# A change to a kernel

A Trainium2 kernel in Tile. Each change is traced through the code before it is run; then its result is given, and at the end why.

## The inputs

From the reference program:

~~~python
D_MODEL = 1024
BATCH = 1
SEQ = 1024
DEPTH = 1
CHUNK = 64
NORM_EPS = 1e-6
BRANCH_WIDTH = D_MODEL // 2
N_BRANCH = 3
GLA_HEADS = 4
GLA_DK = BRANCH_WIDTH // GLA_HEADS
GLA_DV = BRANCH_WIDTH // GLA_HEADS
GLA_RANK = 16
GLA_GATE_NORM = 16.0
S5_GROUP_CH = 16
S5_GROUPS = BRANCH_WIDTH // S5_GROUP_CH
S5_STATE = 64
S5_WIDTH = S5_GROUPS * S5_GROUP_CH
ML_HEADS = 4
ML_DH = BRANCH_WIDTH // ML_HEADS
ML_CONV = 4
D_FF = 2816
FFN_CONV = 3
GLA_QK = GLA_HEADS * GLA_DK
GLA_V = GLA_HEADS * GLA_DV
ML_W = ML_HEADS * ML_DH
IN_SPLITS = (GLA_QK, GLA_QK, GLA_V, GLA_RANK, GLA_V, S5_WIDTH,
             ML_W, ML_W, ML_W, ML_HEADS, ML_HEADS, ML_W, N_BRANCH * D_MODEL)
D_IN = sum(IN_SPLITS)
SPLIT_POINTS = tuple(int(v) for v in np.cumsum(IN_SPLITS)[:-1])
kernel_name = "hybrid_gla_s5_mlstm_convffn"
~~~

The reference program's inputs, by name, type and shape:

~~~text
x: float32 [1, 1024, 1024]
norm_mix_pre: float32 [1, 1024]
norm_mix_post: float32 [1, 1024]
norm_ffn_pre: float32 [1, 1024]
norm_ffn_post: float32 [1, 1024]
w_in: float32 [1, 1024, 7704]
gla_w_gk: float32 [1, 16, 512]
gla_b_gk: float32 [1, 512]
gla_norm: float32 [1, 128]
gla_w_proj: float32 [1, 512, 1024]
s5_a_re: float32 [1, 32, 64]
s5_a_im: float32 [1, 32, 64]
s5_log_dt: float32 [1, 32]
s5_b_re: float32 [1, 32, 64, 16]
s5_b_im: float32 [1, 32, 64, 16]
s5_c_re: float32 [1, 32, 16, 64]
s5_c_im: float32 [1, 32, 16, 64]
s5_d: float32 [1, 32, 16]
s5_w_glu: float32 [1, 512, 512]
s5_b_glu: float32 [1, 512]
s5_w_proj: float32 [1, 512, 1024]
ml_conv_w: float32 [1, 4, 1024]
ml_conv_b: float32 [1, 1024]
ml_b_i: float32 [1, 4]
ml_b_f: float32 [1, 4]
ml_w_proj: float32 [1, 512, 1024]
w_out: float32 [1, 1024, 1024]
ffn_w_up: float32 [1, 1024, 2816]
ffn_w_gate: float32 [1, 1024, 2816]
ffn_conv_w: float32 [1, 3, 2816]
ffn_conv_b: float32 [1, 2816]
ffn_w_down: float32 [1, 2816, 1024]
~~~

## The kernel

This version passes the check below. Parts that the changes do not touch are left out, as marked.

~~~python
import math
from contextlib import ExitStack
import concourse.bass as bass
import concourse.tile as tile
from concourse import mybir
from concourse._compat import with_exitstack
from concourse.masks import make_identity
F32 = mybir.dt.float32
F32R = mybir.dt.float32r
I32 = mybir.dt.int32
AF = mybir.ActivationFunctionType
ALU = mybir.AluOpType
AX = mybir.AxisListType
PSUM = bass.MemoryType.PSUM
DRAM = bass.MemoryType.DRAM
S = 1024
D = 1024
W = 512
RAW = 1
H = 4
DH = 128
DFF = 2816
NF = DFF // 128
EPS = 1e-6
C_Q, C_K, C_V, C_LR, C_R, C_SU = 0, 512, 1024, 1536, 1552, 2064
C_MQ, C_MK, C_MV, C_MI, C_MF, C_MO, C_G = 2576, 3088, 3600, 4112, 4116, 4120, 4632
@with_exitstack
def hybrid_layer(ctx: ExitStack, tc: tile.TileContext, a, out, dbg=None):
    nc = tc.nc
    pe, dve, act, pool, sync = nc.tensor, nc.vector, nc.scalar, nc.gpsimd, nc.sync
    const = ctx.enter_context(tc.tile_pool(name="const", bufs=1))
    wpool = ctx.enter_context(tc.tile_pool(name="w", bufs=2))
    small = ctx.enter_context(tc.tile_pool(name="small", bufs=4))
    ps2 = ctx.enter_context(tc.tile_pool(name="ps2", bufs=2, space=PSUM))
    ps1 = ctx.enter_context(tc.tile_pool(name="ps1", bufs=1, space=PSUM))
    dram = ctx.enter_context(tc.tile_pool(name="dram", bufs=1, space=DRAM))
    def big():
        return ps2.tile([128, 2, 512], F32, tag="z", name="z")
    def bank(shape):
        return ps1.tile(shape, F32, tag="m", name="m", bufs=3)
    wide = [False]
    def bank2(shape):
        if wide[0]:
            return bank(shape)
        return ps1.tile(shape, F32, tag="q", name="q", bufs=1)
    ident = const.tile([128, 128], F32, name="ident")
    make_identity(nc, ident)
    neghalf = const.tile([128, 8], F32, name="neghalf")
    pool.memset(neghalf, -0.5)
    warm = small.tile([128, 8], F32, tag="rd", name="warm")
    act.activation(warm, neghalf, AF.Square)
    pow_ins = []
    def rstd_of(ssq, n, width):
        r = small.tile([128, n], F32, tag="rstd", name="rstd")
        pool.tensor_scalar(r, ssq, 1.0 / width, EPS, op0=ALU.mult, op1=ALU.add)
        pow_ins.append(pool.tensor_tensor(r, r, neghalf[:, 0:n], op=ALU.pow))
        return r
    def after(first, then):
        tc.add_manual_dep(then.ins, first.ins.name,
                          mybir.DependencyInfo(mybir.DependencyClass.NoSync, mybir.DependencyReason.DATA),
                          reason="order")
    chain = [False]
    tail = {}
    def ordered(eng, ins):
        if chain[0]:
            if eng in tail:
                after(tail[eng], ins)
            tail[eng] = ins
        return ins
    since = []
    def split(hi, lo, src):
        made = (ordered("act", act.copy(hi, src)),
                ordered("dve", dve.tensor_tensor(lo, src, hi.bitcast(F32), op=ALU.subtract)))
        free_.update(i.ins.name for i in made)
        for first, then in zip(since, made):
            after(first, then)
        return made
    def load_w(srcs, rows, cols, late=None, keep=None):
        raw = wpool.tile([128, rows, cols], F32, tag="raw", name="raw", bufs=RAW)
        hi, lo = keep or [wpool.tile([128, rows, cols], F32R, tag=q, name=q) for q in ("hi", "lo")]
        for dst, src in srcs(raw):
            sync.dma_start(dst, src)
        if late is None:
            for k in range(0, rows, rows // 2):
                ks = slice(k, k + rows // 2)
                split(hi[:, ks, :], lo[:, ks, :], raw[:, ks, :])
        else:
            late.append((hi, lo, raw))
        return hi, lo
    def col_tiles(w, cols):
        n = len(cols)
        return load_w(
            lambda raw: [
                (raw[:, :, i * 128:(i + 1) * 128],
                 w[:, c:c + 128].rearrange("(k p) c -> p k c", p=128))
                for i, c in enumerate(cols)
            ],
            w.shape[0] // 128, n * 128)
    def wide_tile(w, c0, n):
        return load_w(lambda raw: [(raw, w[:, c0:c0 + n].rearrange("(k p) c -> p k c", p=128))],
                      w.shape[0] // 128, n)
    def chan_major(wt, i, xh, xl, ps=None, ns=(0, 1)):
# ... lines 103 to 115 left out
    def note(first=None):
        traced = nc.cur_bb.bb.instructions
        bound, work = set(), 0.0
        for ins in traced[seen[0]:]:
# ... lines 120 to 124 left out
            if first is not None and e not in bound and e in newest:
                bound.add(e)
                tc.add_manual_dep(ins, newest[e],
# ... lines 128 to 133 left out
    def resume(turn_):
        note()
        try:
            wait = next(turn_[1])
        except StopIteration:
            turns.remove(turn_)
            wait = 0.0
        now[0] += note(turn_)
        turn_[0] = now[0] + wait
    def spawn(gen, wait=0.0):
        turns.append([now[0] + wait, gen])
        return turns[-1]
    def tick(us):
        now[0] += us
        due = sorted((t for t in turns if t[0] <= now[0]), key=lambda t: t[0])
        for t in due[:2]:
            resume(t)
    def finish_turn(turn_):
        while any(t is turn_ for t in turns):
            resume(turn_)
    def flat(ps):
        return ps.rearrange("p a b -> p (a b)")
    MVB = 0
    v_dram = [dram.tile([8, 128, W], F32, name=f"v{b}") for b in range(2)]
    su_dram = dram.tile([8, 128, W], F32, name="su")
    su_rows = su_dram.rearrange("i p c -> (i p) c").rearrange("(b j) c -> b j c", j=8)
    y_dram = [dram.tile([128, S], F32, name=f"y{j}") for j in range(4)]
    o_dram = [[dram.tile([128, S], F32, name=f"o{b}_{j}") for j in range(H)] for b in range(3)]
    x1_dram = [dram.tile([128, D], F32, name=f"x1_{i}") for i in range(8)]
    ustack, phase1 = ExitStack(), ExitStack()
    up = ustack.enter_context(tc.tile_pool(name="u", bufs=1, reuse_waits="tile"))
    uk = [tuple(up.tile([128, 4, S], F32R, name=f"u{kh}{q}") for q in "hl") for kh in range(2)]
    evp = phase1.enter_context(tc.tile_pool(name="ev", bufs=2))
    s5p = phase1.enter_context(tc.tile_pool(name="s5", bufs=1))
    mc = phase1.enter_context(tc.tile_pool(name="mc", bufs=1))
    gp = phase1.enter_context(tc.tile_pool(name="g", bufs=14))
    def g(shape, dt=F32):
        return gp.tile(shape, dt, tag="g", name="g")
    def q4(shape):
        return s5p.tile(shape, F32, tag="q4", name="q4", bufs=8)
    def u_hi(k, n):
        return uk[k // 4][0][:, k % 4, n * 512:(n + 1) * 512]
    def u_lo(k, n):
        return uk[k // 4][1][:, k % 4, n * 512:(n + 1) * 512]
    w_in = a["w_in"][0]
    def transpose_split(src, hi_of, lo_of, first=None):
        for hf in range(2):
            ps = bank([128, 4, 128])
            for k in range(4):
                ins = pe.transpose(ps[:, k, :], src[:, (hf * 4 + k) * 128:(hf * 4 + k + 1) * 128], ident)
                if first is not None:
                    after(first, ins)
            made = split(hi_of(hf), lo_of(hf), ps)
        return made
    def tok_mm(wt, i, lhs, put, c0, to=None, mid=None):
        hi, lo = wt
        ps = big()[:, 0, 0:hi.shape[2]] if to is None else to([128, hi.shape[2]])
        for k in range(8):
            for p, (l, r) in enumerate(((0, hi), (1, hi), (0, lo))):
                pe.matmul(ps, lhs(l, k, i), r[:, k, :],
                          start=(k == 0 and p == 0), stop=(k == 7 and p == 2))
            if k == 3:
                tick(1.45)
                if mid:
                    mid()
        put(i, c0, ps)
        tick(1.45)
    def tok_lhs(l, k, i):
        return uk[k // 4][l][:, k % 4, i * 128:(i + 1) * 128]
    def put_dram(dst):
        def put(i, c0, ps):
            n = min(ps.shape[1], W - c0)
            t = evp.tile([128, n], F32, tag="ev", name="ev")
            ordered("act", act.copy(t, ps[:, 0:n]))
            sync.dma_start(dst[i, :, c0:c0 + n], t)
            if n < ps.shape[1]:
                ordered("act", act.copy(lif[:, i, :], ps[:, n:]))
        return put
    lif = mc.tile([128, 8, 24], F32, name="lif")
    VN = 268
    def load_x(i):
        xt = g([128, D])
        for hf in range(2):
            c = slice(hf * 512, (hf + 1) * 512)
            sync.dma_start(xt[:, c], a["x"][0, i * 128:(i + 1) * 128, c])
        return xt
    ones = mc.tile([128, 128], F32, name="ones")
    pool.memset(ones, 1.0)
    row = g([1, D])
    sync.dma_start(row, a["norm_mix_pre"])
    xts = [load_x(0)]
    hi0, lo0 = (wpool.tile([128, 8, VN], F32R, tag=q, name=q) for q in ("hi", "lo"))
    hi1, lo1 = (wpool.tile([128, 8, VN], F32R, tag=q, name=q) for q in ("hi", "lo"))
    raw0 = wpool.tile([128, 8, VN], F32, tag="raw", name="raw", bufs=RAW)
    raw1 = {}
    def load_v(k):
        sync.dma_start(raw0[:, k:k + 2, :],
                       w_in[k * 128:(k + 2) * 128, C_V:C_V + VN].rearrange("(k p) c -> p k c", p=128))
    def load_v1(k):
        raw1[k] = g([128, 2, VN])
        rows_ = slice(k * 128, (k + 2) * 128)
        sync.dma_start(raw1[k][:, :, 0:260], w_in[rows_, C_V + VN:C_V + VN + 260].rearrange("(k p) c -> p k c", p=128))
        return sync.dma_start(raw1[k][:, :, 260:268], w_in[rows_, C_MI:C_MI + 8].rearrange("(k p) c -> p k c", p=128))
    load_v(0)
    load_v(2)
    xts.append(load_x(1))
    load_v(4)
    load_v(6)
    xts.append(load_x(2))
    for k in range(0, 8, 2):
        early_load = load_v1(k)
    xts.append(load_x(3))
    gps = big()
    for hf in range(2):
        pe.matmul(gps[:, hf, :], ones[0:1, :], row[0:1, hf * 512:(hf + 1) * 512], start=True, stop=True)
    gain = [gps.rearrange("p a b -> p (a b)")]
    xns, ssqs = [], []
    def square(i):
        if 0 < i < 5:
            xts.append(load_x(i + 3))
        xns.append(g([128, D]))
        ssq = small.tile([128, 1], F32, tag="ssq", name="ssq")
        ordered("act", act.activation(xns[i], xts[i], AF.Square, accum_out=ssq))
        ssqs.append(rstd_of(ssq, 1, D))
    def scale(i, parts=1):
        n = D // parts
        for p in range(parts):
            c = slice(p * n, (p + 1) * n)
            ordered("dve", dve.scalar_tensor_tensor(out=xns[i][:, c], in0=xts[i][:, c], scalar=ssqs[i][:, 0:1],
                                                    in1=gain[0][:, c], op0=ALU.mult, op1=ALU.mult))
    def turned(i):
        t = slice(i * 128, (i + 1) * 128)
        transpose_split(xns[i], lambda hf: uk[hf][0][:, :, t], lambda hf: uk[hf][1][:, :, t])
    def chunk0(k):
        split(hi0[:, k:k + 2, :], lo0[:, k:k + 2, :], raw0[:, k:k + 2, :])
    def chunk1(k):
        split(hi1[:, k:k + 2, :], lo1[:, k:k + 2, :], raw1[k])
    def value(w, i, c0, mid=None):
        tok_mm(w, i, tok_lhs, put_dram(v_dram[0]), c0, mid=mid)
    chain[0] = True
    square(0)
    scale(0, 2)
    chunk0(0)
    turned(0)
    chunk0(2)
    square(1)
    chunk0(4)
    scale(1)
    chunk0(6)
    square(2)
    copied = g([128, D])
    ordered("act", act.copy(copied, gain[0]))
    gain[0] = copied
    value((hi0, lo0), 0, 0, lambda: turned(1))
    scale(2)
    square(3)
    for i in range(1, 10):
# ... lines 291 to 295 left out
        if i + 2 < 8:
            scale(i + 2)
        if i + 3 < 8:
            square(i + 3)
# ... lines 300 to 304 left out
    triu = mc.tile([128, 128], F32, name="triu")
    pool.affine_select(triu, ones, pattern=[[1, 128]], compare_op=ALU.is_ge, fill=0.0,
                       base=0, channel_multiplier=-1)
    sgn = mc.tile([128, 1], F32, name="sgn")
    pool.memset(sgn[0:64], 1.0)
    pool.memset(sgn[64:128], -1.0)
    sgnpi = mc.tile([128, 1], F32, name="sgnpi")
# ... lines 312 to 321 left out
    ps = bank([128, 64])
    pe.transpose(ps, rows, ident[0:64, 0:64])
    cols = mc.tile([128, 64], F32, name="cols")
    dve.tensor_copy(cols, ps)
    ngk = mc.tile([128, 4], F32, name="ngk")
    dve.tensor_scalar(ngk, ps[:, 40:44], -1.0, None, op0=ALU.mult)
    half = const.tile([128, 8], F32, name="half")
# ... lines 329 to 332 left out
    ps = bank([128, 88])
    pe.transpose(ps, frow, ident[0:88, 0:88])
    fcol = const.tile([128, 88], F32, name="fcol")
    dve.tensor_copy(fcol, ps)
    cmask = mc.tile([128, S], mybir.dt.bfloat16, name="cmask")
# ... lines 338 to 342 left out
    imask = mc.tile([128, 1, 128], I32, name="imask")
# ... lines 344 to 349 left out
        ps = bank([16, 4, 128])
# ... lines 351 to 361 left out
    wg = mc.tile([128, W], F32R, name="wg")
# ... lines 363 to 365 left out
    def gla_gates(h, E):
        bias = cols[:, 40 + h:41 + h]
        ax, mn, b = g([128, S]), g([128, S]), g([128, S])
        for n in range(2):
            t = slice(n * 512, (n + 1) * 512)
            z = bank([128, 512])
            pe.matmul(z, wg[:, h * 128:(h + 1) * 128], lrx[:, t], start=True, stop=True)
            dve.tensor_scalar(mn[:, t], z, bias, 0.0, op0=ALU.add, op1=ALU.min)
            dve.scalar_tensor_tensor(out=ax[:, t], in0=mn[:, t], scalar=2.0, in1=z, op0=ALU.mult, op1=ALU.subtract)
        act.activation(ax, ax, AF.Exp, bias=ngk[:, h:h + 1])
        act.activation(ax, ax, AF.Ln, bias=1.0)
        yield 10.0
        dve.tensor_tensor(mn, mn, ax, op=ALU.subtract)
# ... lines 379 to 382 left out
        yield 5.0
        act.activation(ax, b, AF.Exp, scale=1.0 / 16)
        dec = small.tile([128, 16], F32, tag="dec", name="dec")
        act.copy(dec, ax[:, 63::64])
        act.activation(b, b, AF.Exp, scale=-1.0 / 16)
        act.activation(mn, mn, AF.Exp, scale=1.0 / 16)
        E[:] = ax, b, mn, dec
    def silu2(ps, to):
        t = g([128, S])
        act.activation(t, flat(ps), AF.Tanh, scale=0.5)
        yield 2.5
        dve.scalar_tensor_tensor(out=t, in0=t, scalar=1.0, in1=flat(ps), op0=ALU.add, op1=ALU.mult)
        to[0] = t
    def gla_inner(h, E, r2):
# ... lines 397 to 439 left out
        for hf in range(2):
# ... lines 441 to 447 left out
            dve.tensor_tensor(oo, oo, pb, op=ALU.add)
            act.activation(sq, oo, AF.Square)
        yield 3.5
        for hf in range(2):
            ssq = small.tile([128, 4], F32, tag="ssq4", name="ssq4")
            dve.tensor_reduce(ssq, os_[hf][:, 1], axis=AX.X, op=ALU.add)
            sums.append(rstd_of(ssq, 4, DH))
        yield 7.0
        for hf in range(2):
# ... lines 457 to 469 left out
    bi = mc.tile([128, 4], F32, name="bi")
    sync.dma_start(bi, a["ml_b_i"][0:1, :].broadcast_to([128, 4]))
    bf = mc.tile([128, 4], F32, name="bf")
    sync.dma_start(bf, a["ml_b_f"][0:1, :].broadcast_to([128, 4]))
    def mt(name, shape=(128, 4, 8)):
        return mc.tile(list(shape), F32, name=name)
    def f32c(t):
        return t.rearrange("p h j -> p (h j)")
    c_dram = dram.tile([32, 128], F32, name="c_dram")
    aa, s_in, enm, kwx, scx = mt("aa"), mt("s_in"), mt("enm"), mt("kwx"), mt("scx")
    kscale = 0.25 * DH ** -0.5
    def ml_gates():
        pack = g([128, 1032])
        free = [0]
        def mt(name, shape=(128, 4, 8)):
            n = math.prod(shape[1:])
            t = pack[0:shape[0], free[0]:free[0] + n]
            free[0] += n
            if len(shape) == 2:
                return t
            d = "abc"[:len(shape) - 1]
            return t.rearrange(f"p ({' '.join(d)}) -> p {' '.join(d)}", **{c: m for c, m in zip(d, shape[1:])})
        ig, xf, lf, e1 = mt("ig"), mt("xf"), mt("lf"), mt("e1")
        for dst, b_, o in ((ig, bi, 16), (xf, bf, 20)):
            dve.tensor_tensor(dst.rearrange("p h j -> p j h"), lif[:, :, o:o + 4],
                              b_.unsqueeze(1).to_broadcast([128, 8, 4]), op=ALU.add)
        dve.scalar_tensor_tensor(out=e1, in0=xf, scalar=-1.0, in1=xf, op0=ALU.mult, op1=ALU.max)
        act.activation(e1, e1, AF.Exp, scale=-1.0)
        act.activation(e1, e1, AF.Ln, bias=1.0)
        yield 6.0
        dve.tensor_scalar(lf, xf, 0.0, None, op0=ALU.min)
        dve.tensor_tensor(lf, lf, e1, op=ALU.subtract)
        yield 5.0
        ps = bank([128, 32])
        pe.matmul(ps, triu, f32c(lf), start=True, stop=True)
# ... lines 505 to 507 left out
        ps = bank([1, 32])
# ... lines 509 to 512 left out
        ps = bank([32, 128])
# ... lines 514 to 519 left out
        ps = bank([1, 32])
# ... lines 521 to 532 left out
        ps = bank([32, 1])
# ... lines 534 to 538 left out
        ps = bank([128, 2, 32])
# ... lines 540 to 543 left out
        ps = bank([128, 32])
# ... lines 545 to 549 left out
        dve.tensor_tensor(enm, bb, ctk, op=ALU.add)
        act.activation(enm, enm, AF.Exp, scale=-1.0)
        dve.tensor_tensor(f32c(kwx), f32c(aa), mb[:, 1, :], op=ALU.subtract)
        act.activation(kwx, kwx, AF.Exp)
# ... lines 554 to 556 left out
    def conv_silu2(ps, j, to):
        z = flat(ps)
        acc, t = g([128, S]), g([128, S])
        act.activation(acc, z, AF.Identity, scale=cols[:, 24 + j:25 + j], bias=cols[:, 32 + j:33 + j])
        yield 2.5
        for k in range(1, 4):
            dve.scalar_tensor_tensor(out=acc[:, k:], in0=z[:, 0:S - k],
                                     scalar=cols[:, (3 - k) * 8 + j:(3 - k) * 8 + j + 1],
                                     in1=acc[:, k:], op0=ALU.mult, op1=ALU.add)
        act.activation(t, acc, AF.Tanh, scale=0.5)
        yield 8.0
        dve.scalar_tensor_tensor(out=t, in0=t, scalar=1.0, in1=acc, op0=ALU.add, op1=ALU.mult)
        yield 4.5
        to.append(t)
    def ml_weights(h):
        wm = g([128, 8, 128])
        sync.dma_start(wm, c_dram[h * 8:(h + 1) * 8, :].unsqueeze(0).broadcast_to([128, 8, 128]))
        for j in range(8):
            act.activation(wm[:, j, :], wm[:, j, :], AF.Exp, scale=-1.0, bias=aa[:, h, j:j + 1])
        pool.affine_select(wm, wm, pattern=[[0, 8], [1, 128]], compare_op=ALU.is_ge, fill=0.0,
                           base=0, channel_multiplier=-1)
        return wm
    def ml_inner(h, wm, ps, of, tms):
# ... lines 580 to 631 left out
        rd = small.tile([128, 8], F32, tag="rd", name="rd")
# ... lines 633 to 651 left out
    def mul(o, x, y):
        pool.tensor_tensor(o, x, y, op=ALU.mult)
    def add(o, x, y):
        pool.tensor_tensor(o, x, y, op=ALU.add)
    def sub(o, x, y):
        pool.tensor_tensor(o, x, y, op=ALU.subtract)
    ptab = s5p.tile([128, 18, 32], F32, name="ptab")
    gtab = s5p.tile([128, 16, 32], F32, name="gtab")
    pr_t, pi_t = ptab[:, 0:9, :], ptab[:, 9:18, :]
    g_r, g_i = gtab[:, 0:8, :], gtab[:, 8:16, :]
    r8, t_hi, t_lo = (s5p.tile([128, 32], F32, name=n) for n in ("r8", "t_hi", "t_lo"))
    drow = s5p.tile([16, 32], F32, name="drow")
    iob = s5p.tile([128, 1, 128], F32, name="iob")
# ... lines 665 to 677 left out
        ps = bank2([128, 2, 32])
# ... lines 679 to 683 left out
        after(last_a, pool.tensor_tensor(mg, ldt, a_re, op=ALU.mult))
        act.activation(r8, mg, AF.Exp, scale=8.0)
# ... lines 686 to 704 left out
        act.activation(cs, th, AF.Sin, scale=0.5)
# ... lines 706 to 725 left out
        def cmul(o_r, o_i, x_r, x_i, y_r, y_i, n):
            mul(o_r, x_r, y_r)
            mul(tp[:, 0:n, :], x_i, y_i)
            sub(o_r, o_r, tp[:, 0:n, :])
            mul(o_i, x_r, y_i)
            mul(tp[:, 0:n, :], x_i, y_r)
            add(o_i, o_i, tp[:, 0:n, :])
# ... lines 733 to 744 left out
    def s5_load(s):
        gs = slice(s * 4, s * 4 + 4)
        bst = s5p.tile([128, 2, 4, 16], F32, tag="bst", name="bst", bufs=1)
        for i, nm, p0 in ((0, "s5_b_re", 0), (0, "s5_b_im", 64), (1, "s5_b_im", 0), (1, "s5_b_re", 64)):
            sync.dma_start(bst[p0:p0 + 64, i], a[nm][0, gs].rearrange("g p h -> p g h"))
        cl = s5p.tile([64, 3, 64], F32, tag="cl", name="cl", bufs=1)
        for i, nm in ((0, "s5_c_re"), (1, "s5_c_im"), (2, "s5_c_re")):
            sync.dma_start(cl[:, i, :], a[nm][0, gs].rearrange("g h p -> (g h) p"))
        return bst, cl
    def s5_set(s):
# ... lines 755 to 757 left out
        c0 = (s % 2) * 64
        def over_j(t):
            return t.unsqueeze(2).to_broadcast(full)
        def over_h(t):
            return t.rearrange("p n g -> p g n").unsqueeze(3).to_broadcast(full)
# ... lines 763 to 769 left out
        ps = bank2([128, 2, 64])
        for i in range(2):
            pe.transpose(ps[:, i, :], cl[:, i:i + 2, :].rearrange("p a b -> p (a b)"), ident[0:64, 0:64])
        ca = s5p.tile([128, 4, 9, 16], F32, tag="ca", name="ca", bufs=1)
        c1 = s5p.tile([128, 4, 16], F32, tag="c1", name="c1", bufs=1)
# ... lines 775 to 790 left out
        act.activation(sn, ph, AF.Sin, scale=sgnpi[:, 0:1])
        act.activation(cs, ph, AF.Sin, scale=math.pi)
        act.activation(cs, cs, AF.Square)
        act.activation(cs, cs, AF.Identity, scale=-2.0, bias=1.0)
# ... lines 795 to 800 left out
        ps = bank2(sq_)
# ... lines 802 to 804 left out
        ps = bank(sq_)
# ... lines 806 to 809 left out
        kt = s5p.tile([16, 4, 15, 16], F32, tag="kt", name="kt", bufs=1)
        pool.memset(kt[:, :, 0:7, :], 0.0)
        ps = bank2([16, 4, 128])
# ... lines 813 to 816 left out
        dd = s5p.tile([16, 4, 16], F32, tag="dd", name="dd", bufs=1)
# ... lines 818 to 825 left out
        if s % 2 == 0:
            ysp.append(s5p.tile([128, 8, 128], F32, tag="ys", name="ys", bufs=1))
        ys = ysp[-1]
        dst = ys[:, :, c0:c0 + 64].rearrange("p j (g h) -> p g j h", h=16)
        ps = bank2(sq_)
# ... lines 831 to 834 left out
        ps = bank(sq_)
# ... lines 836 to 843 left out
        def vtt(o, x, y, op):
            dve.tensor_tensor(o, x, y, op=op)
# ... lines 846 to 861 left out
        ps = bank2(sq_)
# ... lines 863 to 868 left out
    def s5_turn(s, ys):
        for e in range(2):
            ps = bank2([128, 4, 128])
            for q in range(4):
                pe.transpose(ps[:, q, :], ys[:, e * 4 + q, :], ident)
            yt = q4([128, 4, 128])
            act.activation(yt, ps, AF.Gelu_apprx_tanh)
            sync.dma_start(y_dram[s // 2][:, e * 512:(e + 1) * 512], yt.rearrange("p a b -> p (a b)"))
            yield 3.0
    ysp = []
    def s5_all():
        s5_base()
        yield 20.0
        for s in range(8):
            while s // 4 not in su_done:
                yield 2.0
            yield from s5_set(s)
            yield 2.5
    tg_dram = [dram.tile([128, 4, 512], F32, name=f"tg{i}") for i in range(4)]
    def sums(e, d):
        dve.tensor_tensor(d[1], d[1], e[1], op=ALU.subtract)
        dve.tensor_tensor(e[1], e[1], e[0], op=ALU.subtract)
        dve.tensor_tensor(e[0], d[1], e[0], op=ALU.add)
        dve.tensor_tensor(d[0], d[0], e[0], op=ALU.subtract)
        return e[1], e[0], d[1], d[0]
    def mixed():
        for k in range(4):
            ts = [g([128, S]) for _ in range(2)]
            for t, (hi, lo) in zip(ts, uk):
                dve.tensor_tensor(t, hi[:, k, :].bitcast(F32), lo[:, k, :].bitcast(F32), op=ALU.add)
                yield 3.0
            made = sums(*([t[:, 0:512], t[:, 512:]] for t in ts))
            for i in range(4):
                sync.dma_start(tg_dram[i][:, k, :], made[i])
            yield 4.0
    def su_half(hf):
        wt = wide_tile(w_in, C_SU + hf * 256, 256)
        for i in range(8):
            tok_mm(wt, i, tok_lhs, put_dram(su_dram), hf * 256)
            if i == 1 and hf == 0:
                gates.append(spawn(gla_gates(0, E)))
                spawn(ml_gates(), 10.0)
        su_done.append(hf)
# ... lines 912 to 914 left out
    E = []
# ... lines 916 to 919 left out
    for h in range(H):
# ... lines 921 to 934 left out
        if h + 1 < H:
            nxt.append(col_tiles(w_in, [C_K + (h + 1) * 128, C_Q + (h + 1) * 128]))
            E = later
        ps = chan_major(rw, h % 2, u_hi, u_lo)
        spawn(silu2(ps, r2))
    for hf in range(2):
        wt = wide_tile(w_in, C_MV + hf * 256, 256)
        for i in range(8):
            tok_mm(wt, i, tok_lhs, put_dram(v_dram[1]), hf * 256, bank if hf == i == 0 else None)
    made_tm = [[] for _ in range(H)]
    def ml_out(ow, h):
        ps = chan_major(ow, h % 2, u_hi, u_lo)
        tm = g([128, S])
        act.activation(tm, flat(ps), AF.Tanh, scale=0.5)
        made_tm[h].append(tm)
    for h in range(H):
        wt = nxt.pop(0) if nxt else col_tiles(w_in, [C_MK + h * 128, C_MQ + h * 128])
        wm = ml_weights(h)
        ps = chan_major(wt, 0, u_hi, u_lo)
        of = []
        spawn(ml_inner(h, wm, ps, of, made_tm[h]))
        ps = chan_major(wt, 1, u_hi, u_lo)
# ... lines 957 to 963 left out
    m_dram = dram.tile([8, 128, 6, 128], F32, name="m")
    gate_dram = [[dram.tile([128, S], F32, name=f"gate{b}{j}") for j in range(8)] for b in range(3)]
    pend = []
    def flush():
        while pend:
            pend.pop(0)()
    def merge(t):
        return t.rearrange("p a b -> p (a b)")
    def f32v(t):
        return t.bitcast(F32)
    def pair_sums(base, c, e, d):
        for kh, t in enumerate((e, d)):
            for n in range(2):
                hi, lo = base(kh, n)
                made = dve.tensor_tensor(t[n], f32v(hi)[:, :, c], f32v(lo)[:, :, c], op=ALU.add)
                if since:
                    after(since[1], made)
        return sums(e, d)
    def strassen(stack, base, spare):
        tpl = stack.enter_context(tc.tile_pool(name="st", bufs=1, reuse_waits="tile"))
        xp = stack.enter_context(tc.tile_pool(name="sx", bufs=1, reuse_waits="tile"))
        tp = stack.enter_context(tc.tile_pool(name="sc", bufs=2, reuse_waits="tile"))
        ut = [tuple(tpl.tile([128, 4, 512], F32R, name=f"t{i}{q}") for q in "hl") for i in range(4)]
        def fill(t_dram, c):
            for i in (1, 0, 2, 3):
                sync.dma_start(f32v(ut[i][1])[:, :, c], t_dram[i][:, :, c])
        def settle(i, c=slice(0, 512), ks=(slice(0, 2), slice(2, 4))):
            for k in ks:
                split(ut[i][0][:, k, c], ut[i][1][:, k, c], f32v(ut[i][1])[:, k, c])
        def combos(pair):
            c = slice(pair * 128, (pair + 1) * 128)
            ts = []
            for kh, tag in enumerate(("xh", "xl")):
                t = xp.tile([128, 3, 512], F32, tag=tag, name=tag)
                ts.append([t[:, n].rearrange("p (k c) -> p k c", k=4) for n in range(2)])
            for i, src in enumerate(pair_sums(base, c, *ts)):
                split(ut[i][0][:, :, c], ut[i][1][:, :, c], src)
        def prep(raw, swap):
            ah = wpool.tile([128, 4, 512], F32R, tag="hi", name="hi")
            al = wpool.tile([128, 4, 512], F32R, tag="lo", name="lo")
            if swap:
                bh, bl = spare
            else:
                bh = xp.tile([128, 3, 512], F32R, tag="xh", name="xh")
                bl = xp.tile([128, 3, 512], F32R, tag="xl", name="xl")
# ... lines 1009 to 1019 left out
        def prod(ps, w, i, b):
            (hi, lo), (bh, bl) = w, b
            for k in range(4):
                c = slice(k * 128, (k + 1) * 128)
                for p, (l, r) in enumerate(((hi, bh), (hi, bl), (lo, bh))):
                    pe.matmul(ps, l[:, i, c], r[:, k, :], start=(k == 0 and p == 0), stop=(k == 3 and p == 2))
            return ps
        def plus(o, x, y):
            return dve.tensor_tensor(o, x, y, op=ALU.add)
        def run(w):
            wa, wb = w
            za, zb = big(), big()
            u = tp.tile([128, S], F32, tag="u", name="u")
            gt = tp.tile([128, S], F32, tag="gt", name="gt")
# ... lines 1034 to 1046 left out
    def gate_raw(b, jj):
        c0 = C_G + b * D + jj * 256
        raw = wpool.tile([128, 2, 8, 128], F32, tag="raw", name="raw", bufs=RAW)
        for i in range(2):
            sync.dma_start(raw[:, i], w_in[:, c0 + i * 128:c0 + (i + 1) * 128].rearrange("(k p) c -> p k c", p=128))
        return raw
    def prep_std(raw, behind=()):
        hi = wpool.tile([128, 2, 8, 128], F32R, tag="hi", name="hi")
        lo = wpool.tile([128, 2, 8, 128], F32R, tag="lo", name="lo")
        for i in range(2):
            made = split(hi[:, i], lo[:, i], raw[:, i])
            for first, then in zip(behind, made):
                after(first, then)
        return hi, lo
    def std(w, e, ns=(0, 1), ps=None):
        return chan_major((w[0][:, e], w[1][:, e]), 0, xs[0], xs[1], ps, ns)
    def put_gate(dst, t, src):
        ins = act.activation(t, src, AF.Tanh, scale=0.5)
        sync.dma_start(dst, t)
        return ins
    xs = (u_hi, u_lo)
# ... lines 1068 to 1071 left out
    while turns:
        b, jj = gpairs.pop(0)
        nw = prep_std(gate_raw(*gpairs[0]))
        for e in range(2):
            ps = flat(std(w, e))
            put_gate(gate_dram[b][jj * 2 + e], g([128, S]), ps)
        w = nw
# ... lines 1079 to 1081 left out
    def u_base(kh, n):
        return tuple(t[:, :, n * 512:(n + 1) * 512] for t in uk[kh])
    (fill, settle, _), prep, run, tp = strassen(gstack, u_base, None)
    fill(tg_dram, slice(0, 512))
    while gpairs:
        b, jj = gpairs.pop(0)
        raw = gate_raw(*gpairs[0]) if gpairs else None
        if isinstance(w[0], tuple):
            nw = prep(raw, False) if gpairs else None
            u, gt, _, last_adds = run(w)
            srcs = dsts = (u, gt)
        else:
# ... lines 1094 to 1097 left out
            settle(3)
            srcs = [flat(std(w, e)) for e in range(2)]
            dsts = [tp.tile([128, S], F32, tag=t, name=t) for t in ("u", "gt")]
        last_tanhs = [put_gate(gate_dram[b][jj * 2 + e], dsts[e], srcs[e]) for e in range(2)]
# ... lines 1102 to 1105 left out
    kp = ctx.enter_context(tc.tile_pool(name="k", bufs=1, reuse_waits="tile"))
    def tiles(name, n):
        return pstack.enter_context(tc.tile_pool(name=name, bufs=n, reuse_waits="tile"))
# ... lines 1109 to 1113 left out
    def halves(j, src, sc, where):
        th_, tl = (ohl[where][j // 2].tile([128, S], F32R, tag="ohl", name="ohl") for _ in range(2))
        hi_ins = ordered("act", act.mul(th_, src, sc))
        lo_ins = ordered("dve", dve.scalar_tensor_tensor(out=tl, in0=src, scalar=sc, in1=th_.bitcast(F32),
                                                         op0=ALU.mult, op1=ALU.subtract))
        early.append((hi_ins, lo_ins))
        return th_, tl
    def merge_tile(j):
        return mg[j > 1].tile([128, S], F32, tag="mg", name="mg")
    def staged(src):
        t = op.tile([128, S], F32, tag="or", name="or")
        sync.dma_start(t, src)
        return t
    def load_o(srcs, where):
        ts = [staged(src) for src in srcs]
        return [halves(j, ts[j], 1.0, where) for j in range(H)]
    def half_of(xs_, q):
        return lambda k, n: xs_[k][q][:, n * 512:(n + 1) * 512]
    early = []
    def load_y():
# ... lines 1134 to 1136 left out
        raw = kp.tile([128, 4, 512], F32, tag="k", name="wglu")
# ... lines 1138 to 1141 left out
        hi, lo = (wpool.tile([128, 4, 512], F32R, tag=q, name=q) for q in ("hi", "lo"))
# ... lines 1143 to 1150 left out
    def glu(raws, ys, ws):
        outs = []
        for j in range(4):
            ps = chan_major(ws, j, half_of(ys, 0), half_of(ys, 1))
            t = op2.tile([128, S], F32, tag="pt", name="pt")
            act.activation(t, flat(ps), AF.Tanh, scale=0.5, bias=half[:, j:j + 1])
            y = raws[j]
            o = op.tile([128, S], F32, tag="or", name="or")
# ... lines 1159 to 1164 left out
    def load_wo(nh, kh, where=wpool, stage=None):
        raws = []
        for k in range(0, 4, 2):
            r0 = (kh * 4 + k) * 128
            if stage:
                raw = stage.tile([128, 2, 512], F32, tag="x1", name="raw")
            elif k == 0:
                both = wpool.tile([128, 4, 512], F32, tag="raw", name="raw", bufs=RAW)
                raw = both[:, 0:2]
            else:
                raw = both[:, 2:4]
            sync.dma_start(raw, a["w_out"][0, r0:r0 + 256, nh * 512:(nh + 1) * 512]
                           .rearrange("(k p) c -> p k c", p=128))
            raws.append(raw)
        hi, lo = (where.tile([128, 4, 512], F32R, **(dict(tag=q, name=q) if where is wpool else dict(name=f"wo{q}{kh}")))
# ... lines 1180 to 1183 left out
    def project(b, os_):
# ... lines 1185 to 1188 left out
        for j in range(8):
# ... lines 1190 to 1193 left out
            t = op2.tile([128, S], F32, tag="pt", name="pt")
            sync.dma_start(t, gate_dram[b][j])
            ps = chan_major(ws, j % 4, half_of(os_, 0), half_of(os_, 1))
            dst = merged[j] if b == 0 else t
            dve.scalar_tensor_tensor(out=dst, in0=t, scalar=1.0, in1=flat(ps), op0=ALU.add, op1=ALU.mult)
            if b == 2:
                dve.tensor_tensor(merged[j], merged[j], t, op=ALU.add)
            elif b == 1:
                last_m[:] = [dve.tensor_tensor(t if j < 6 else merged[j], merged[j], t, op=ALU.add)]
                if j < 6:
                    sync.dma_start(m_dram[:, :, j, :].rearrange("i p t -> p i t"),
# ... lines 1205 to 1210 left out
    m67 = kp.tile([128, 2, S], F32, tag="k", name="m67")
# ... lines 1212 to 1221 left out
    u2p = ffn1.enter_context(tc.tile_pool(name="u2", bufs=1, reuse_waits="tile"))
    ub = {(kh, n): tuple(u2p.tile([128, 4, 512], F32R, name=f"u2{kh}{n}{q}") for q in "hl")
          for kh, n in ((0, 0), (1, 0), (1, 1), (0, 1))}
    t2_dram = [dram.tile([128, 4, 512], F32, name=f"t2{i}") for i in range(4)]
    with tc.tile_pool(name="mx", bufs=1, reuse_waits="tile") as mx, tc.tile_pool(name="dt", bufs=2, reuse_waits="tile") as dt, tc.tile_pool(name="dx", bufs=2, reuse_waits="tile") as dx, tc.tile_pool(name="dy", bufs=2, reuse_waits="tile") as dy, tc.tile_pool(name="wo", bufs=1, reuse_waits="tile") as wop:
        ms = {}
        def load_m(i):
            mr = dt.tile([128, 6, 128], F32, tag="mr", name="mr")
            mh, ml = (dt.tile([128, 8, 128], F32R, tag=q, name=q) for q in ("mh", "ml"))
            ms[i] = mh, ml, big()
            sync.dma_start(mr, m_dram[i])
            return split_m(i, slice(0, 6), mr)
        def split_m(i, ks, src):
            mh, ml, _ = ms[i]
            return (act.mul(mh[:, ks, :], src, 0.5),
                    dve.scalar_tensor_tensor(out=ml[:, ks, :], in0=src, scalar=0.5,
                                             in1=mh[:, ks, :].bitcast(F32), op0=ALU.mult, op1=ALU.subtract))
        def split_last(i):
            return split_m(i, slice(6, 8), m67[:, :, i * 128:(i + 1) * 128])
        def out_mm(i, nh, ks):
            mh, ml, ps = ms[i]
            for k in ks:
                hi, lo = wo[nh, k // 4]
                for p, (l, r) in enumerate(((mh, hi), (ml, hi), (mh, lo))):
                    ins = pe.matmul(ps[:, nh, :], l[:, k, :], r[:, k % 4, :],
                                    start=(k == 0 and p == 0), stop=(k == 7 and p == 2))
            return ins
# ... lines 1249 to 1263 left out
        gpost = wop.tile([128, D], F32, name="gpost")
        sync.dma_start(gpost, a["norm_mix_post"][0:1, :].broadcast_to([128, D]))
        gpre = wop.tile([128, D], F32, name="gpre")
        sync.dma_start(gpre, a["norm_ffn_pre"][0:1, :].broadcast_to([128, D]))
        for i in range(8):
            ts = slice(i * 128, (i + 1) * 128)
            if i < 2:
                out_mm(i, 0, (6, 7))
            else:
                load_m(i)
                split_last(i)
# ... lines 1275 to 1278 left out
            x1 = dx.tile([128, D], F32, tag="x1", name="x1")
            xr = dy.tile([128, D], F32, tag="xr", name="xr")
            sync.dma_start(xr, a["x"][0, ts, :])
            ssq = small.tile([128, 1], F32, tag="ssq", name="ssq")
            act.activation(x1, flat(ps), AF.Square, accum_out=ssq)
            r = rstd_of(ssq, 1, D)
            dve.scalar_tensor_tensor(out=x1, in0=flat(ps), scalar=r[:, 0:1], in1=gpost, op0=ALU.mult, op1=ALU.mult)
            dve.tensor_tensor(x1, x1, xr, op=ALU.add)
            sync.dma_start(x1_dram[i], x1)
            def post(first=None, x1=x1, xr=xr, ts=ts, i=i):
                ssq = small.tile([128, 1], F32, tag="ssq", name="ssq")
                act.activation(xr, x1, AF.Square, accum_out=ssq)
                r = rstd_of(ssq, 1, D)
                dve.scalar_tensor_tensor(out=xr, in0=x1, scalar=r[:, 0:1], in1=gpre, op0=ALU.mult, op1=ALU.mult)
                n, c = ts.start // 512, slice(ts.start % 512, ts.start % 512 + 128)
                last_post[:] = transpose_split(xr, lambda hf: ub[hf, n][0][:, :, c],
                                               lambda hf: ub[hf, n][1][:, :, c], first)
                if i in (4, 5):
                    ts_ = [mx.tile([128, 2, 4, 128], F32, tag=t, name=t) for t in ("me", "md")]
                    made = pair_sums(lambda kh, n: ub[kh, n], c, *([t[:, 0], t[:, 1]] for t in ts_))
                    for j in range(4):
                        sync.dma_start(t2_dram[j][:, :, c], made[j])
            pend.append(post)
        flush()
    def v_hi(k, n):
        return ub[k // 4, n][0][:, k % 4, :]
    def v_lo(k, n):
        return ub[k // 4, n][1][:, k % 4, :]
    w_up, w_gt, w_dn = a["ffn_w_up"][0], a["ffn_w_gate"][0], a["ffn_w_down"][0]
    h_dram = [dram.tile([128, S], F32, name=f"h{f}") for f in range(NF)]
    NSTD = 2
    xs = (v_hi, v_lo)
    (fill, settle, combos), prep, run, tp = strassen(ffn1, lambda kh, n: ub[kh, n], ub[0, 1])
    def f_raw(f):
        fc = slice(f * 128, (f + 1) * 128)
        raw = wpool.tile([128, 2, 8, 128], F32, tag="raw", name="raw", bufs=RAW)
        for i, w in enumerate((w_up, w_gt)):
            sync.dma_start(raw[:, i], w[:, fc].rearrange("(k p) c -> p k c", p=128))
        return raw
    def conv(f, src):
        cv = cvs[f % 2]
        first = act.activation(cv, src, AF.Identity, scale=fcol[:, 44 + f:45 + f], bias=fcol[:, 66 + f:67 + f])
        for k in (1, 2):
            ins = dve.scalar_tensor_tensor(out=cv[:, k:], in0=src[:, 0:S - k],
                                           scalar=fcol[:, (2 - k) * 22 + f:(2 - k) * 22 + f + 1],
                                           in1=cv[:, k:], op0=ALU.mult, op1=ALU.add)
            if k == 1:
                lastc[:] = [first, ins]
        conved[:] = [first, ins]
        act.activation(cv, cv, AF.Gelu_apprx_tanh)
        return cv
    lastc, conved = [], []
    cv2 = kp.tile([128, 2, S], F32, tag="k", name="cv")
    cvs = [cv2[:, j, :] for j in range(2)]
    def close(f, u, g_):
        cv = conv(f, u)
        dve.tensor_tensor(cv, cv, g_, op=ALU.mult)
        (pool if f == NF - 1 else sync).dma_start(h_dram[f], cv)
    w = prep_std(f_raw(0))
    done = 0
    for f in range(NF):
        nw = None
        if f + 1 < NF:
            if f + 1 < NSTD:
                nw = prep_std(f_raw(f + 1), last_post)
                fill(t2_dram, slice(0, 256))
                combos(2)
            else:
                nw = prep(f_raw(f + 1), (f + 1 - NSTD) % 2)
        if f < NSTD:
            zs = [big(), big()]
            for ns in (((0,), (1,)) if f == 0 else ((0, 1),)):
                for e in range(2):
                    std(w, e, ns, zs[e])
            close(f, flat(zs[0]), flat(zs[1]))
        else:
            u, gt, mark, _ = run(w)
            close(f, u, gt)
# ... lines 1357 to 1368 left out
    dp = ctx.enter_context(tc.tile_pool(name="dn", bufs=1, reuse_waits="tile"))
    dm = ctx.enter_context(tc.tile_pool(name="dm", bufs=1, reuse_waits="tile"))
    groups = ((0, 2), (2, 2), (4, 1), (5, 2), (7, 2), (9, 2))
    NG = len(groups)
    def block(name, of=dp):
        return [of.tile([128, n, 512], F32, name=f"{name}{k}") for k, n in groups]
    bx, a11, a12, by, a21 = (block(n) for n in ("bx", "aa", "ab", "by", "ac"))
    a22 = block("ad", dm)
    gfin = kp.tile([128, 2, S], F32, tag="k", name="gfin")[:, 0, :]
    acc = [dm.tile([128, 512], F32, name=f"acc{t}") for t in range(4)]
    third = [dm.tile([128, 4, 512], F32R, name=f"third{q}") for q in "hl"]
    c11 = wpool.tile([128, 4, 512], F32, tag="raw", name="c11", bufs=RAW)
    c11 = [c11[:, t, :] for t in range(4)]
    p5 = [a21[t // 2][:, t % 2, :] for t in range(4)]
    t12 = [a21[3 + t // 2][:, t % 2, :] for t in range(4)]
    scr = a21[5][:, 0, :]
    x1b = [a12[g] for g in (0, 1, 3, 4)]
    ssqs = [[dm.tile([128, 2], F32, name=f"ss{m}{t}") for t in range(4)] for m in range(2)]
    def load_h(dst, th, kh, g, eng):
        k0, n = groups[g]
        for e in range(n):
            eng.dma_start(dst[g][:, e], h_dram[kh * 11 + k0 + e][:, th * 512:(th + 1) * 512])
    def load_d(dst, kh, nh, g):
        k0, n = groups[g]
        r0 = (kh * 11 + k0) * 128
        sync.dma_start(dst[g], w_dn[r0:r0 + n * 128, nh * 512:(nh + 1) * 512].rearrange("(k p) c -> p k c", p=128))
    def load_step(s):
        m, g = divmod(s, NG)
        if m == 0:
            load_h(a11, 0, 0, g, pool if g == 0 else sync)
            load_d(bx, 0, 0, g)
        elif m == 1:
# ... lines 1401 to 1414 left out
    def slots(s):
        return [t[s % NG] for t in (bx, by, a11, a12, a21, a22)]
# ... lines 1417 to 1419 left out
        ops = (None, None, (r, r, z, ALU.add), (y, y, x, ALU.subtract), (q, q, p, ALU.subtract),
               (p, z, p, ALU.subtract), (x, y, x, ALU.subtract))[m]
# ... lines 1422 to 1431 left out
    def prep_step(s):
# ... lines 1433 to 1438 left out
        else:
            hi, lo = ((t[:, 0:n], t[:, 2:2 + n]) for t in
                      (wpool.tile([128, 4, 512], F32R, tag=q, name=q) for q in ("hi", "lo")))
# ... lines 1442 to 1452 left out
    def down_mm(ps, hi, lo, n, t, first=False, last=False):
        c = slice(t * 128, (t + 1) * 128)
        for e in range(n):
            for i, (l, r) in enumerate(((hi, hi), (lo, hi), (hi, lo))):
                pe.matmul(ps, l[0][:, e, c], r[1][:, e, :], start=(first and e + i == 0),
                          stop=(last and e == n - 1 and i == 2))
    def vadd(o, x, y):
        return dve.tensor_tensor(o, x, y, op=ALU.add)
    def vsub(o, x, y):
        return dve.tensor_tensor(o, x, y, op=ALU.subtract)
    def weigh(src, ssq, c, dst=None):
        act.activation(scr, src, AF.Square, accum_out=ssq[:, c:c + 1])
        return dve.tensor_tensor(src if dst is None else dst, src, gfin[:, c * 512:(c + 1) * 512], op=ALU.mult)
    def load_x1(half_, t):
        sync.dma_start(x1b[t], x1_dram[half_ * 4 + t].rearrange("p (c n) -> p c n", c=2))
    def weigh_first(src, ssq, c):
        ins = weigh(src, ssq, c)
        pool.tensor_scalar(ssq[:, c:c + 1], ssq[:, c:c + 1], 1.0 / D, EPS, op0=ALU.mult, op1=ALU.add)
        return ins
    def finish(half_, t, parts):
        ssq = ssqs[half_][t]
        new = 1 - half_
        r = small.tile([128, 1], F32, tag="ssq", name="rfin")
        pool.tensor_scalar(r, ssq[:, new:new + 1], 1.0 / D, ssq[:, half_:half_ + 1], op0=ALU.mult, op1=ALU.add)
        ordered("pool", pool.tensor_tensor(r, r, neghalf[:, 0:1], op=ALU.pow))
        rows = slice((half_ * 4 + t) * 128, (half_ * 4 + t + 1) * 128)
        def rest():
            for c in (new, half_):
                src, x1 = parts[c], x1b[t][:, c, :]
                ordered("dve", dve.scalar_tensor_tensor(out=src, in0=src, scalar=r[:, 0:1], in1=x1,
                                                        op0=ALU.mult, op1=ALU.add))
                sync.dma_start(out[0, rows, c * 512:(c + 1) * 512], src)
        return rest
    def collect(m, t, ps):
# ... lines 1487 to 1500 left out
        elif m == 5:
# ... lines 1502 to 1504 left out
            load_x1(1, t)
        else:
            ordered("dve", vsub(acc[t], acc[t], ps))
            ordered("dve", weigh(acc[t], ssqs[1][t], 0, c11[t]))
            return finish(1, t, (c11[t], p5[t]))
    NS = 7 * NG
    COLLECT = 1
# ... lines 1512 to 1515 left out
    for m in range(7):
        if m % 2:
            za, zb = big(), big()
            pss = [za[:, 0, :], za[:, 1, :], zb[:, 0, :], zb[:, 1, :]]
        else:
            pss = [bank2([128, 512])] + [bank([128, 512]) for _ in range(3)]
        for g in range(NG):
# ... lines 1523 to 1552 left out
_INS = ['x', 'norm_mix_pre', 'norm_mix_post', 'norm_ffn_pre', 'norm_ffn_post', 'w_in',
# ... lines 1554 to 1558 left out
_OUTS = [((1, 1024, 1024), 'float32')]
def kernel(**inputs):
# ... lines 1561 to 1567 left out
    for name in _INS:
        a = _np.ascontiguousarray(inputs[name])
        arrays[f"in_{name}_dram"] = a
        args[name] = nc.dram_tensor(f"in_{name}_dram", a.shape, _mybir.dt.from_np(a.dtype), kind="ExternalInput").ap()
    outs = []
    for i, (shape, dtype) in enumerate(_OUTS):
        dt = _mybir.dt.from_np(_np.dtype(dtype))
        outs.append(nc.dram_tensor(f"out_{i}_dram", shape, dt, kind="ExternalOutput").ap())
# ... lines 1576 to 1580 left out
~~~

## The check

Each version is built for the chip and then run in the instruction-level simulator with its race detector on. The run must end, and the outputs must be finite and agree with the reference within bounds. A version can fail by a data race, a semaphore race, a deadlock, NaN or inf, wrong values, a read of memory that it has not written, or a refusal by the build. The simulator fills memory that was never written with NaN and refuses most reads of bytes that still belong to an earlier tile. Tile gives a tile its slot at its first write; tiles of one tag take their slots in the order in which the code first writes them, while other ready work may be reordered; a deadlock over slots is found when the kernel is built.

## Change 1, to the kernel above

~~~diff
--- before.py
+++ after.py
@@ -22,6 +22,7 @@
 DFF = 2816
 NF = DFF // 128
 EPS = 1e-6
+ROOT = D ** -0.5
 C_Q, C_K, C_V, C_LR, C_R, C_SU = 0, 512, 1024, 1536, 1552, 2064
 C_MQ, C_MK, C_MV, C_MI, C_MF, C_MO, C_G = 2576, 3088, 3600, 4112, 4116, 4120, 4632
 @with_exitstack
@@ -52,6 +53,9 @@
     pow_ins = []
     def rstd_of(ssq, n, width):
         r = small.tile([128, n], F32, tag="rstd", name="rstd")
+        if width == D:
+            pow_ins.append(pool.tensor_scalar(r, ssq, EPS, -0.5, op0=ALU.add, op1=ALU.pow))
+            return r
         pool.tensor_scalar(r, ssq, 1.0 / width, EPS, op0=ALU.mult, op1=ALU.add)
         pow_ins.append(pool.tensor_tensor(r, r, neghalf[:, 0:n], op=ALU.pow))
         return r
@@ -205,7 +209,7 @@
             n = min(ps.shape[1], W - c0)
             t = evp.tile([128, n], F32, tag="ev", name="ev")
             ordered("act", act.copy(t, ps[:, 0:n]))
-            sync.dma_start(dst[i, :, c0:c0 + n], t)
+            act.dma_start(dst[i, :, c0:c0 + n], t)
             if n < ps.shape[1]:
                 ordered("act", act.copy(lif[:, i, :], ps[:, n:]))
         return put
@@ -253,7 +257,7 @@
             xts.append(load_x(i + 3))
         xns.append(g([128, D]))
         ssq = small.tile([128, 1], F32, tag="ssq", name="ssq")
-        ordered("act", act.activation(xns[i], xts[i], AF.Square, accum_out=ssq))
+        ordered("act", act.activation(xns[i], xts[i], AF.Square, scale=ROOT, accum_out=ssq))
         ssqs.append(rstd_of(ssq, 1, D))
     def scale(i, parts=1):
         n = D // parts
@@ -1280,14 +1284,14 @@
             xr = dy.tile([128, D], F32, tag="xr", name="xr")
             sync.dma_start(xr, a["x"][0, ts, :])
             ssq = small.tile([128, 1], F32, tag="ssq", name="ssq")
-            act.activation(x1, flat(ps), AF.Square, accum_out=ssq)
+            act.activation(x1, flat(ps), AF.Square, scale=ROOT, accum_out=ssq)
             r = rstd_of(ssq, 1, D)
             dve.scalar_tensor_tensor(out=x1, in0=flat(ps), scalar=r[:, 0:1], in1=gpost, op0=ALU.mult, op1=ALU.mult)
             dve.tensor_tensor(x1, x1, xr, op=ALU.add)
             sync.dma_start(x1_dram[i], x1)
             def post(first=None, x1=x1, xr=xr, ts=ts, i=i):
                 ssq = small.tile([128, 1], F32, tag="ssq", name="ssq")
-                act.activation(xr, x1, AF.Square, accum_out=ssq)
+                act.activation(xr, x1, AF.Square, scale=ROOT, accum_out=ssq)
                 r = rstd_of(ssq, 1, D)
                 dve.scalar_tensor_tensor(out=xr, in0=x1, scalar=r[:, 0:1], in1=gpre, op0=ALU.mult, op1=ALU.mult)
                 n, c = ts.start // 512, slice(ts.start % 512, ts.start % 512 + 128)
@@ -1461,20 +1465,19 @@
     def vsub(o, x, y):
         return dve.tensor_tensor(o, x, y, op=ALU.subtract)
     def weigh(src, ssq, c, dst=None):
-        act.activation(scr, src, AF.Square, accum_out=ssq[:, c:c + 1])
+        act.activation(scr, src, AF.Square, scale=ROOT, accum_out=ssq[:, c:c + 1])
         return dve.tensor_tensor(src if dst is None else dst, src, gfin[:, c * 512:(c + 1) * 512], op=ALU.mult)
     def load_x1(half_, t):
         sync.dma_start(x1b[t], x1_dram[half_ * 4 + t].rearrange("p (c n) -> p c n", c=2))
     def weigh_first(src, ssq, c):
         ins = weigh(src, ssq, c)
-        pool.tensor_scalar(ssq[:, c:c + 1], ssq[:, c:c + 1], 1.0 / D, EPS, op0=ALU.mult, op1=ALU.add)
+        pool.tensor_scalar(ssq[:, c:c + 1], ssq[:, c:c + 1], EPS, None, op0=ALU.add)
         return ins
     def finish(half_, t, parts):
         ssq = ssqs[half_][t]
         new = 1 - half_
         r = small.tile([128, 1], F32, tag="ssq", name="rfin")
-        pool.tensor_scalar(r, ssq[:, new:new + 1], 1.0 / D, ssq[:, half_:half_ + 1], op0=ALU.mult, op1=ALU.add)
-        ordered("pool", pool.tensor_tensor(r, r, neghalf[:, 0:1], op=ALU.pow))
+        ordered("pool", pool.tensor_scalar(r, ssq[:, new:new + 1], ssq[:, half_:half_ + 1], -0.5, op0=ALU.add, op1=ALU.pow))
         rows = slice((half_ * 4 + t) * 128, (half_ * 4 + t + 1) * 128)
         def rest():
             for c in (new, half_):
~~~

### Trace

1. The diff, hunk by hunk.
- A module constant `ROOT = D ** -0.5` is added; D is 1024.
- `rstd_of` gains a branch for `width == D`: one `pool.tensor_scalar` (add EPS, pow -0.5) into `r`, tag "rstd", appended to `pow_ins`.
- `put_dram` issues its store of `t` (tag "ev", 2 slots) from `act` in place of `sync`. The destinations are `v_dram[0]`, `v_dram[1]` and `su_dram`.
- `square`, the x1 loop and `post` give the Square `scale=ROOT`.
- `weigh` gets the same scale; `weigh_first` now only adds EPS.
- `finish` replaces two Pool instructions by one: add the pointer scalar `ssq[:, half_:half_ + 1]`, then pow -0.5.

2. ROOT. `D = 1024` stands a few lines above `ROOT = D ** -0.5`, at module level, so the name exists before any function runs. The value is 1/32, a power of two. D is not rebound in the printed text. Closed.

3. Arithmetic of `rstd_of`. Before: r = (ssq/1024 + 1e-6)^-0.5, with ssq the sum of x². Now Square receives x/32, so the accumulated value is the sum of x²/1024, and r = (ssq + 1e-6)^-0.5. The Trainium skill's ScalarE pages state that ACTIVATE computes func(scale·in + bias) and that the accumulator adds the function results, so the scale lies inside the square. Multiplying by 1/32 is exact apart from subnormals. The formulas agree.

4. Does some call take the new branch with an unscaled sum? Printed callers with width D:
- `square(i)` calls `rstd_of(ssq, 1, D)`, scale added.
- The x1 loop, scale added.
- `post`, scale added.

`gla_inner` calls `rstd_of(ssq, 4, DH)` with 128, so 128 != 1024 and the old two instructions remain, fed by a `tensor_reduce` over squares without scale. Part of `gla_inner` and `ml_inner` is left out; a call there cannot be judged. Every printed call matches its branch.

5. Does the square's main output now come out wrong by a factor? Square also writes `xns[i]`, `x1`, `xr` and `scr`. `scale` then writes all columns of `xns[i]` from `xts[i]`; with `parts=2` the slices 0:512 and 512:1024 cover it. The x1 loop overwrites `x1` from `flat(ps)`. `post` overwrites `xr` from `x1`. `scr` has no printed reader. No printed consumer sees a squared value.

6. Operand legality of `pool.tensor_scalar(r, ssq, EPS, -0.5, op0=ALU.add, op1=ALU.pow)`. `ssq` and `r` are [128, 1] float32 in SBUF, from `small`; Pool touches no PSUM. Both constants are immediates. Pow on Pool already appears in `pool.tensor_tensor(r, r, neghalf[:, 0:n], op=ALU.pow)`, and two-op tensor_scalar on Pool appears in the old first line. The pairing of pow with the scalar form is new; the Trainium skill does not say whether a microcode limit applies. No printed line gives a reason for refusal; a residual risk stays. The base is at least 1e-6, so the power is finite.

7. `pow_ins` bookkeeping. Each `rstd_of` call appended one instruction before and appends one now, the last writer of `r` in both cases. An index into the list from a left-out line would still name the same call. The removed intermediate Pool write had only the in-place pow as reader, so no wait of another instruction is lost.

8. The store on the ACT queue. The writer is `act.copy(t, ps[:, 0:n])`, the reader is the DMA. Question: can the DMA start before the copy lands because both sit on one engine? Tile tracks read-after-write on the tile `t` and emits the semaphore waits; the code sets none by hand, and no critical section surrounds it. Slots: trip i=0 takes ev slot 0, i=1 slot 1, i=2 slot 0 again; its copy waits for the release of the first `t`, which depends on the first DMA. In the last trip, i=7, slot 1 waits on i=5's store. DMA i depends on copy i only, never on copy i+2, so no cycle forms.

9. Could the in-order ACT queue close a cycle? With `n < ps.shape[1]`, the second 268-column block has c0 = 268: n = min(268, 244) = 244, leaving 24 columns for `lif`, whose last axis is 24. The `lif` copy is chained behind the `t` copy; the DMA is not in `ordered`. The DMA's need is an earlier ACT copy, so the queue can issue it wherever it is placed after that copy. `note` adds edges from newest instructions of an engine; its body is partly left out, and the DMA now may count as an ACT instruction there. What is visible, `tc.add_manual_dep(ins, newest[e]`, binds an instruction just traced to one recorded before it, so the direction is trace order. The ACT chain also follows trace order. No cycle appears.

10. Does any reader of `v_dram` or `su_dram` lose its order? These are Tile DRAM tiles, with dependences through the tile and not through queue position. The skill's DMA page says one queue does not order two DMAs, so the earlier SP placement protected nothing either: the completion semaphore orders the reader. Issuing from ACT is HWDGE, and the copy is float32 to float32, with no cast, accumulate or transpose, so no SWDGE-only feature is needed. Rows are at least 244×4 = 976 bytes, 128 partitions, far below 65,535 descriptors per engine. Closed.

11. `weigh` and `weigh_first`. `ssq` column c now holds the half sum divided by 1024; `weigh_first` makes it s_first/1024 + EPS, with `None` as second scalar, as in `dve.tensor_scalar(lf, xf, 0.0, None, op0=ALU.min)`. In `finish(1, t, ...)`, new = 0 and half_ = 1: the printed call before it is `weigh(acc[t], ssqs[1][t], 0, c11[t])`, so column 0 is the new, EPS-free one. r = (s0/1024 + s1/1024 + EPS)^-0.5, EPS counted once, as before. For half 0 the columns swap; the calls in `collect` are left out, but both helper functions preserve the old contract at `finish`.

12. `finish` operand and order. The pointer scalar is [128, 1] float32 SBUF in the first position and the immediate in the second; the old form had them exchanged. `r` has its first write in the ordered Pool instruction rather than an unordered one before it. Question: does this deadlock tag "ssq", 4 slots? The fifth `rfin` waits for the first one's readers in `rest`. Formerly the ordered pow also stood behind that slot wait, through its own `r`. The Pool chain thus has the same blocking point, and its edges follow code order. No new wait arises.

13. Weighing. The three normalisation rewrites agree algebraically and their printed data paths are covered. The riskiest new access is the ACT-issued read of `t`, closed by `ordered("act", act.copy(t, ps[:, 0:n]))` as its tracked writer and the 2-slot release. What stays open is the scalar pow form on Pool and left-out callers. The forecast is that the version passes.

Verdict before the run: it passes the check (chance of passing: 84 in 100).

### Result

The version was refused by the build.

~~~text
AssertionError: tensor_scalar on nc.gpsimd: op0=add and op1=pow must each be one of bypass, add, subtract, mult, max, min, is_equal, is_gt, is_ge, is_le, is_lt, the Pool engine's TENSOR_SCALAR op set (neuron-cc: NCC_IXCG966 "Instruction engine check failed (Pool)"; a bit-vector op pair is a Vector-engine-only form there, NCC_IBIR766). not_equal and the bit-vector ops run on nc.vector.tensor_scalar; divide, pow, mod and abs_max on neither engine's tensor_scalar
  line 1580, in kernel: hybrid_layer(tc, args, outs[0])
  line 278, in hybrid_layer: square(0)
  line 261, in square: ssqs.append(rstd_of(ssq, 1, D))
  line 57, in rstd_of: pow_ins.append(pool.tensor_scalar(r, ssq, EPS, -0.5, op0=ALU.add, op1=ALU.pow))
~~~

## Trying a fix

The build refuses `pool.tensor_scalar` because `op1=pow` is outside the Pool engine's TENSOR_SCALAR op set; `op0=add` is inside it. The path is `square(0)`, then `rstd_of(ssq, 1, D)`: width 1024 equals `D`, so the branch added by the change runs at its first call. Before, pow reached Pool only through `pool.tensor_tensor` with `neghalf`, and `tensor_scalar` carried only mult and add. The same slip stands in `finish`, where the change joined add and pow; the build stopped before tracing it. This repair supplies the power through `tensor_tensor` at both places and keeps the sums already divided by 1024. Moving the form to `nc.vector` would not help, since the message excludes pow from both engines' `tensor_scalar`.

~~~diff
--- before.py
+++ after.py
@@ -55,5 +55,6 @@
         r = small.tile([128, n], F32, tag="rstd", name="rstd")
         if width == D:
-            pow_ins.append(pool.tensor_scalar(r, ssq, EPS, -0.5, op0=ALU.add, op1=ALU.pow))
+            pool.tensor_scalar(r, ssq, EPS, None, op0=ALU.add)
+            pow_ins.append(pool.tensor_tensor(r, r, neghalf[:, 0:n], op=ALU.pow))
             return r
         pool.tensor_scalar(r, ssq, 1.0 / width, EPS, op0=ALU.mult, op1=ALU.add)
@@ -1478,5 +1479,6 @@
         new = 1 - half_
         r = small.tile([128, 1], F32, tag="ssq", name="rfin")
-        ordered("pool", pool.tensor_scalar(r, ssq[:, new:new + 1], ssq[:, half_:half_ + 1], -0.5, op0=ALU.add, op1=ALU.pow))
+        pool.tensor_tensor(r, ssq[:, new:new + 1], ssq[:, half_:half_ + 1], op=ALU.add)
+        ordered("pool", pool.tensor_tensor(r, r, neghalf[:, 0:1], op=ALU.pow))
         rows = slice((half_ * 4 + t) * 128, (half_ * 4 + t + 1) * 128)
         def rest():
~~~

Both powers return to the `tensor_tensor` form that the passing kernel used, and the remaining `tensor_scalar` calls on Pool only add. `EPS` is still counted once and `ROOT` supplies the division by 1024. No tile or slot is added, and the Pool writes of `r` match the passing version in number and order. The refusal came at `square(0)`, so it may hide a fault of the ACT-issued stores in `put_dram`, whose interplay with the partly left-out `note` is the main risk. Chance of passing: 85 in 100.

The patched version passed the check.

The run confirms that the fault is cured for the check, with the ACT-issued stores and the `ROOT` scaling in place; no hunk was tested alone, and the patched version was not run on a chip. Given up is the fusing of add and pow into one Pool instruction, in `rstd_of` and `finish`. The forecast's "only add" is false: `rstd_of` keeps `op0=ALU.mult, op1=ALU.add` for width `DH`.

## Why change 1 failed

The rule that decides comes from the message: an op is judged for the instruction form that carries it, and both ops of a Pool `tensor_scalar` must be in that form's set. Before the change these lines were protected by splitting the work: `tensor_scalar` scaled and added, and the exponent came from the tile `neghalf` as the second input of a `tensor_tensor`.

On a chip. The build refuses this version, so no program exists and nothing reaches a chip.

The trace in hindsight. Step 6 went wrong. It quoted the failing instruction and said "No printed line gives a reason for refusal". It took pow in `tensor_tensor` on Pool, and two-op `tensor_scalar` with mult and add, as jointly supporting a `tensor_scalar` with pow; neither shows that. It did call the pairing new and a residual risk, and step 13 left it open, but the forecast was still a pass.

The printed code held a hint, not proof: a whole tile is filled by `pool.memset(neghalf, -0.5)` so that a constant exponent can be a tensor operand, although the scalar form would need no tile. The exact op set stands in the message only.

Step 12 checked in `finish` the operand positions and slot order but not the op. Step 13 named the ACT-issued read of `t` as the riskiest new access; the patched version keeps that store and passed. The arithmetic of steps 3 and 11 is kept there too, and the outputs agreed with the reference within bounds.

To carry over. When an instruction is written or two are merged into one, check each op against the set allowed for that instruction form on that engine. `pow` accepted in Pool's `tensor_tensor` does not make it legal in `tensor_scalar`, which by the message takes it on neither Pool nor Vector.
